# A change to a kernel

A Trainium2 kernel in raw Bass. Each change is traced through the code before it is run; then its result is given, and at the end why.

## The inputs

From the reference program:

~~~python
D_MODEL = 1024
BATCH = 1
SEQ = 2048
DEPTH = 1
DEC_BATCH = 8
DEC_SEQ = 8
PAST_LEN = 8192
PAGE_SIZE = 128
A_HEADS = 8
A_HEAD_DIM = 64
D_A = A_HEADS * A_HEAD_DIM
Q_BLOCK = 128
FORGET_BIAS = 3.0
B_HEADS = 4
B_KEY_DIM = 64
B_VAL_DIM = 128
D_BK = B_HEADS * B_KEY_DIM
D_B = B_HEADS * B_VAL_DIM
GLA_LOW_RANK = 16
GLA_TAU = 16.0
GLA_CHUNK = 64
D_C = D_MODEL // 2
CONV_W = 3
N_BRANCH = 3
EPS = 1e-6
SPLIT_SIZES = (D_A, D_A, D_A, A_HEADS, D_A,
               D_BK, D_BK, D_B, GLA_LOW_RANK, D_B,
               D_C, D_C, D_C, D_C,
               N_BRANCH * D_MODEL)
N_IN = sum(SPLIT_SIZES)
kernel_name = 'hybrid_fox_gla_shortconv_decode_step'
_drawn_inputs = setup_inputs
def setup_inputs(seed: int = 0) -> dict:
    key = jax.random.key(seed)
    ks = jax.random.split(key, 24)
    f32 = jnp.float32
    n_pages = PAST_LEN // PAGE_SIZE
    n_used = DEC_BATCH * n_pages
    n_pool = (n_used * 5) // 4
    def nrm(k, shape, s):
        return jax.random.normal(k, shape, f32) * s
    x_prompt = nrm(ks[0], (BATCH, SEQ, D_MODEL), 1.0)
    x_sample = nrm(ks[1], (DEC_BATCH, DEC_SEQ, D_MODEL), 1.0)
    cache_k = nrm(ks[2], (DEPTH, n_pool, PAGE_SIZE, A_HEADS, A_HEAD_DIM), 1.0)
    cache_v = nrm(ks[3], (DEPTH, n_pool, PAGE_SIZE, A_HEADS, A_HEAD_DIM), 1.0)
    cache_logf = jax.nn.log_sigmoid(FORGET_BIAS + nrm(ks[4], (DEPTH, n_pool, PAGE_SIZE, A_HEADS), 1.0))
    state_gla = nrm(ks[5], (DEPTH, DEC_BATCH, B_HEADS, B_KEY_DIM, B_VAL_DIM), 0.5)
    state_conv = nrm(ks[6], (DEPTH, DEC_BATCH, CONV_W - 1, D_C), 1.0)
    page_table = jax.random.permutation(ks[7], n_pool)[:n_used].reshape(DEC_BATCH, n_pages).astype(jnp.int32)
    g_norm = 1.0 + nrm(ks[8], (DEPTH, D_MODEL), 0.05)
    w_in = nrm(ks[9], (DEPTH, D_MODEL, N_IN), D_MODEL ** -0.5)
    b_forget = FORGET_BIAS + nrm(ks[10], (DEPTH, A_HEADS), 0.1)
    w_gla_up = nrm(ks[11], (DEPTH, GLA_LOW_RANK, D_BK), GLA_LOW_RANK ** -0.5)
    b_gla = nrm(ks[12], (DEPTH, D_BK), 0.01)
    g_gla = 1.0 + nrm(ks[13], (DEPTH, D_B), 0.05)
    conv_w = nrm(ks[14], (DEPTH, CONV_W, D_C), CONV_W ** -0.5)
    w_branch_a = nrm(ks[15], (DEPTH, D_A, D_MODEL), D_A ** -0.5)
    w_branch_b = nrm(ks[16], (DEPTH, D_B, D_MODEL), D_B ** -0.5)
    w_branch_c = nrm(ks[17], (DEPTH, D_C, D_MODEL), D_C ** -0.5)
    w_out = nrm(ks[18], (DEPTH, D_MODEL, D_MODEL), D_MODEL ** -0.5)
    g_final = 1.0 + nrm(ks[19], (D_MODEL,), 0.05)
    return {'x_prompt': x_prompt, 'x_sample': x_sample,
            'cache_k': cache_k, 'cache_v': cache_v, 'cache_logf': cache_logf,
            'state_gla': state_gla, 'state_conv': state_conv, 'page_table': page_table,
            'g_norm': g_norm, 'w_in': w_in, 'b_forget': b_forget, 'w_gla_up': w_gla_up,
            'b_gla': b_gla, 'g_gla': g_gla, 'conv_w': conv_w, 'w_branch_a': w_branch_a,
            'w_branch_b': w_branch_b, 'w_branch_c': w_branch_c, 'w_out': w_out, 'g_final': g_final}
def setup_inputs(seed=0):
    import zlib
    import numpy as np
    out = dict(_drawn_inputs(seed))
    spreads = {}
    factors = {'cache_logf': 5.088, 'b_gla': 8.0, 'g_gla': 3.897}
    for name, (base, spread) in spreads.items():
        noise = np.random.default_rng([zlib.crc32(name.encode()), seed]).standard_normal(out[name].shape)
        drawn = base * np.exp(spread * noise) if base else spread * noise
        out[name] = __import__('jax').numpy.asarray(drawn.astype(out[name].dtype))
    for name, factor in factors.items():
        out[name] = (out[name] * factor).astype(out[name].dtype)
    return out
~~~

## The kernel

This version passes the check below. Parts that the changes do not touch are left out, as marked.

~~~python
from contextlib import ExitStack
import concourse.bass as bass
from concourse import mybir
from concourse.alu_op_type import AluOpType as ALU
ACT = mybir.ActivationFunctionType
AX = mybir.AxisListType
F32 = mybir.dt.float32
F32R = mybir.dt.float32r
BF16 = mybir.dt.bfloat16
I32 = mybir.dt.int32
P = 128
D_MODEL = 1024
KC = D_MODEL // P
SEQ, DEC_BATCH, DEC_SEQ = 2048, 8, 8
# ... lines 15 to 35 left out
class Pool:
# ... lines 37 to 47 left out
    def sem(self, name):
        self.used.append(self.nc.alloc_semaphore(f"{self.phase}_{name}"))
# ... lines 50 to 103 left out
def wait_from(eng, sem, count):
    if not isinstance(count, int) or count > 0:
        eng.wait_ge(sem, count)
def project(nc, arena, x_all, g_norm, w_main, w_tail, h_ops, z, tail_t, kv_out, g_gla, conv_w, state_conv, ext_prompt, ext_sample,
# ... lines 108 to 116 left out
    LAST = TILES - 1
# ... lines 118 to 120 left out
    for j in range(len(PAIRED)):
        for f in range(PHASES):
            UNITS += [("mm", j, f, tp) for tp in range(HT)]
            if f in (0, 4):
                UNITS.append(("sa", j, f))
# ... lines 126 to 133 left out
        elif x[2] in OUT_TILE:
# ... lines 135 to 175 left out
    for j in range(len(PAIRED)):
        for f in range(PHASES):
            if (j, f) != (len(PAIRED) - 1, PHASES - 1):
                for k, tp in enumerate((2, 4, 6, 7)):
                    at = UNIT_OF["sa", j, f] if k == HK - 1 and f in (0, 4) else UNIT_OF["mm", j, f, tp]
                    SPLIT_AT.setdefault(at, []).append(slice_of(j, f, 0) + HK + k)
        for k in range(HK):
            SUMS_AT.setdefault(UNIT_OF["mm", j, 0, 1 + k], []).append(("t1", j, k))
            SUMS_AT.setdefault(UNIT_OF["mm", j, 1, (0, 1, 3, 5)[k]], []).append(("t24", j, k))
            SUMS_AT.setdefault(UNIT_OF["mm", j, 3, k], []).append(("t3", j, k))
            if j + 1 < len(PAIRED):
                for f, part in ((3, "r11"), (4, "r22"), (5, "r12"), (6, "r21")):
                    LOADS_AT.setdefault(UNIT_OF["mm", j, f, 2 + k], []).append((part, j + 1, k))
    PART = {"r11": (0, 0), "r12": (1, 0), "r21": (0, 1), "r22": (1, 1)}
    OPS = []
    for i in range(TILES):
        if i < HT:
            OPS.append([("ring", 0, i), ("ring", 1, i)])
        elif i == HT:
            OPS.append([("sample", n, None) for n in range(3)])
        else:
            tp = i - HT - 1
            OPS.append([("ring", 3, tp), ("ring", 6, tp), ("stage", 5, tp), ("stage", 2, tp), ("stage", 4, tp)])
    TURN = [[sum(map(len, OPS[:i])) + n for n in range(len(OPS[i]))] for i in range(TILES)]
    TURNS = sum(map(len, OPS))
    FIRST = 3
    def ring_at(i, n):
        return 2 * (i if i < HT else i - 1) + n
    def stage_at(i, n):
        return 3 * (i - HT - 1) + n - 2
    def unit_reading(q):
        i = q // 2
        return UNIT_OF["va", i if i < HT else i + 1]
    STREAM = 4 * HT
    STREAMED = [(j, f, tp) for j in range(len(PAIRED)) for f in range(PHASES) for tp in range(HT)]
# ... lines 211 to 221 stand in the diff
    HALVES = [P >> (i + 1) for i in range(7)]
    LEVELS = len(HALVES)
    S_HALVES = [h for h in HALVES if 2 * h <= DEC_SEQ]
    INV_TAU = 1.0 / GLA_TAU
    FORGET_STEP = {UNIT_OF["mm", 0, 2, 0] + 2 * i: i for i in range(7)}
    PADS = UNIT_OF["mm", 0, 1, 0]
    NEXT_LOADS = {UNIT_OF["mm", len(PAIRED) - 1, 3, 1] + 4 * i: i for i in range(6)}
    FN, FP = TILES * HEADS, PROMPT_TILES * HEADS
    KW = B_KEY
    with ExitStack() as stack:
        m = Pool(nc, stack, "prj")
        ident, gain, taps, cu, x_in, w_raw = arena.ident, arena.gain, arena.taps, arena.cu, arena.x_in, arena.w_raw
        gain_b = m.sb("gain_b", [P, D_B])
        sumsq = m.sb("sumsq", [P, TILES])
        log_ms = m.sb("log_ms", [P, TILES])
        rstd = m.sb("rstd", [P, TILES])
        eps = m.sb("eps", [P, 1])
        h_ring = m.sb("h_ring", [P, H_RING, 2, HK, P], F32R)
        hs = m.sb("hs", [P, 3, HK, 2, SAMPLE], F32R)
# ... lines 241 to 326 left out
        qE_ready, kE_ready, paired, kept = m.sem("qE_ready"), m.sem("kE_ready"), m.sem("paired"), m.sem("kept")
# ... lines 328 to 375 left out
                eng.wait_ge(act_final, GATE_OF[u] + 1)
            elif u in PROD_OF:
                eng.wait_ge(prod_final, PROD_OF[u] + 1)
            else:
                wait_evicted(eng, u)
        def wait_slot(eng, u):
            n = O_OF[u]
            if n >= Z_RING:
                eng.wait_ge(z_stored[n % Z_RING], STORED[OUT_UNITS[n - Z_RING]])
        def wait_stored(eng, b, t):
            u = UNIT_MAKING[b, t]
            eng.wait_ge(z_stored[O_OF[u] % Z_RING], STORED[u])
        def rows_of(t):
            return SAMPLE if t == LAST else P
        def out_of(u):
            return z_sb[0:rows_of(OUTS[u][1]), O_OF[u] % Z_RING]
        def halves_of(c):
            return S_HALVES if c == LAST else HALVES
        def half(hh):
# ... lines 395 to 400 stand in the diff
            return (LEVELS + 1) * c + i
        def operand_parts(i, n):
            kind = OPS[i][n][0]
            if kind == "ring":
                at = h_ring[:, ring_at(i, n) % H_RING]
                return at[:, 0], at[:, 1]
            if kind == "sample":
                return hs[:, n, :, 0], hs[:, n, :, 1]
            at = stage[stage_at(i, n) % STAGES].bitcast(F32R)
            return at[:, 0], at[:, 1]
        def turned_in(i, n):
            cols = SAMPLE if i == HT else P
            return turn_ps[TURN[i][n] % 3][:, 0:HK * cols].rearrange("p (k t) -> p k t", t=cols)
        def tail_cols(i):
            return SAMPLE if i == HT else P
        @block.gpsimd
        def _(pool):
            make_identity(pool, ident, zeroed, ident_ready)
# ... lines 419 to 479 left out
            def distance(c, i):
                n = turn_of_dec(c, i)
                halves = halves_of(c)
# ... lines 483 to 490 left out
            def scale_keys(c, i):
# ... lines 492 to 495 left out
                wait_from(pool, paired, level(c, i) - 1)
                pool.tensor_tensor(kE[:, level(c, i) % 2], kT[:], dec[:, n % 2], ALU.mult).then_inc(kE_ready, 1)
# ... lines 498 to 511 left out
                    pool.wait_ge(summed, summed_by(i, (0, 0, 0, 2)[n]))
                in0, in1, op = ((a21, a22, ALU.add), (a21, a11, ALU.subtract), (sums[0], a11, ALU.subtract),
                                (a12, sums[2], ALU.subtract))[n]
                pool.tensor_tensor(sums[n], in0, in1, op).then_inc(summed, 1)
            pool.wait_ge(tail_loaded, 16)
            pool.tensor_tensor(raw_t[:, 2 * HK:3 * HK], raw_t[:, HK:2 * HK], raw_t[:, 0:HK], ALU.subtract).then_inc(d_ready, 1)
            for k in range(HK):
                pool.wait_ge(va_loaded[0], 16 * HK)
                pool.wait_ge(wlo_ready, HK + k + 1)
                pool.tensor_tensor(raw2[:, 2, k], raw2[:, 2, k], raw2[:, 1, k], ALU.subtract).then_inc(d_ready, 1)
            for i in range(HT, TILES):
                for n in range(1 if i == HT else 4):
                    token_sum(i, n)
            pool.wait_ge(taps_loaded, 16)
            for u in range(len(UNITS)):
                for x in SUMS_AT.get(u, []):
                    weight_sum(*x)
                if u in FORGET_STEP and FORGET_STEP[u] == 0:
                    pool.wait_ge(x_ready, TILES)
# ... lines 531 to 541 stand in the diff
                        convolve(CONV_AT[u - 3 - j], j)
        @block.sync
        def _(sp):
            def load_x(i):
                if 2 <= i <= HT + 1:
                    sp.wait_ge(x_ready, i - 1)
                elif i >= 2:
                    sp.wait_ge(turned, TURN[i - 2][-1 if i - 2 == HT else 1] + 1)
                if i - 2 >= HT:
                    sp.wait_ge(summed, summed_by(i - 2, 3))
                t = ORDER[i]
                sp.dma_start(x_in[:, i % 2], x_all[t * P:(t + 1) * P, :]).then_inc(x_loaded[i % 2], 16)
            def load_part(part, j, k):
                if j >= 1:
                    if part == "r11":
                        sp.wait_ge(wlo_ready, split_count(j - 1, 3, k))
                        sp.wait_ge(t2_ready, (j - 1) * HK + k + 1)
                    elif part == "r22":
                        sp.wait_ge(wlo_ready, split_count(j - 1, 4, k))
# ... lines 561 to 639 left out
            def store_finals(u):
                for lag in (1, 2, 3):
                    v = u - lag
                    if v in OUTS and lag == (2 if v in GATE_OF else 3 if v in PROD_OF else 1):
# ... lines 644 to 654 left out
                sp.dma_start(ext_prompt[0:HALO], rows[0:HALO]).then_inc(pads_stored, 16)
                sp.dma_start(ext_sample[:, 0:HALO], state_conv.rearrange("l n w c -> (l n) w c")).then_inc(halo_stored, 16)
            def load_conv(t):
                n = rows_of(t)
                if t >= 1:
                    sp.wait_ge(yc_stored, 16 * t)
                if t == 0:
                    sp.wait_ge(pads_stored, 48)
                    sp.wait_ge(halo_stored, 16)
                    sp.wait_ge(turned, TURNS)
                wait_stored(sp, Z_CC, t)
                if 1 <= t < LAST:
                    wait_stored(sp, Z_CC, t - 1)
                wait_stored(sp, Z_GC, t)
                for i in range(CONV_W):
                    src = ext_sample[:, i:i + DEC_SEQ] if t == LAST else ext_prompt[t * P + i:(t + 1) * P + i, :]
                    sp.dma_start(cu[0:n, i], src).then_inc(conv_loaded, 16)
                sp.dma_start(cg[0:n], z[Z_GC, t * P:t * P + n, :]).then_inc(conv_loaded, 16)
            def store_conv(t):
# ... lines 674 to 680 stand in the diff
                    wait_stored(sp, Z_VB, c)
                    sp.wait_ge(tail_stored[i % 2], 16 * (i // 2 + 1))
                    sp.wait_ge(pads_stored, 48)
                    wait_from(sp, dots_done, c)
                    wait_from(sp, grown, c - 1)
# ... lines 686 to 692 stand in the diff
                    sp.wait_ge(turned, TURNS)
                    sp.wait_ge(summed, summed_by(LAST, 3))
                    sp.wait_ge(prod_final, len(PROD))
                    sp.wait_ge(fg_step, FG_LAST)
                    sp.wait_ge(fg_stored, 48)
                    view = state_gla.rearrange("l n (c h) k e -> (l n) c (h k) e", h=2)
                    for n in range(DEC_BATCH):
                        sp.dma_start(s_state[:, n], view[n].rearrange("c p e -> p c e")).then_inc(state_loaded, 16)
# ... lines 701 to 708 stand in the diff
            def forget(step):
                if step == 0:
                    for i in (LAST - 1, LAST):
                        sp.wait_ge(tail_stored[i % 2], 16 * (i // 2 + 1))
                    sp.wait_ge(x_ready, TILES)
                    sp.wait_ge(summed, summed_by(LAST, 3))
                    sp.wait_ge(turned, TURNS)
                    sp.wait_ge(pads_stored, 48)
                    sp.dma_start(arena.fg_logits_t[:], tail_t[0:HEADS, 0:SEQ]).then_inc(fg_loaded, 16)
                    sp.dma_start(arena.fg_logits_s[:], tail_t[0:HEADS, SEQ:ROWS]).then_inc(fg_loaded, 16)
                    sp.dma_start(arena.fg_bias[:], b_forget.rearrange("l n -> (l n)").partition_broadcast(P)).then_inc(fg_loaded, 16)
                elif step == 5:
                    lf = arena.fg_lf
                    sp.wait_ge(fg_step, 3)
                    sp.dma_start(logf.rearrange("(t p) h -> p t h", p=P), lf[:]).then_inc(fg_stored, 16)
                    sp.dma_start(logf_prompt.rearrange("l b (t p) h -> p (l b t) h", p=P), lf[:, 0:PROMPT_TILES]).then_inc(fg_stored, 16)
                    sp.dma_start(logf_sample.rearrange("l b s h -> (l b s) h"), lf[0:SAMPLE, PROMPT_TILES]).then_inc(fg_stored, 16)
            def load_next(i):
                sp.wait_ge(wlo_ready, split_count(len(PAIRED) - 1, 3, HK - 1))
# ... lines 728 to 755 left out
            for u in range(len(UNITS) + 3):
# ... lines 757 to 777 left out
                for x in LOADS_AT.get(u, []):
# ... lines 779 to 788 left out
                for c, step in CHUNK_STEP.get(u, []):
# ... lines 790 to 804 left out
        def _(act):
# ... lines 806 to 845 left out
            def evict(u):
# ... lines 847 to 860 left out
                elif OUTS.get(u, (0, 0))[1] == LAST:
# ... lines 862 to 869 left out
                r = rows_of(OUTS[u][1])
                src = out_of(u)
                act.wait_ge(dve_evicted, EVICTED[u])
                if u in GATE_OF:
                    dst = src
                else:
                    dst = sig[0:r, SILU_OF[u] % 2]
                    if SILU_OF[u] >= 2:
                        act.wait_ge(prod_final, PROD_OF[SILU[SILU_OF[u] - 2]] + 1)
                    else:
                        act.wait_ge(st_stored[0], 16 * len(range(0, 3 * HT, STAGES)))
                act.activation(dst, src, ACT.Exp, scale=-1.0).then_inc(sig_step, 1)
                act.wait_ge(sig_step, 2 * n + 1)
                act.activation(dst, dst, ACT.Ln, bias=1.0).then_inc(sig_step, 1)
                act.wait_ge(sig_step, 2 * n + 2)
                act.activation(dst, dst, ACT.Exp, scale=-1.0).then_inc(act_final if u in GATE_OF else sig_ready, 1)
            def move_tail(i):
                n = tail_cols(i)
                act.wait_ge(tail_done, i + 1)
# ... lines 889 to 895 stand in the diff
                    act.wait_ge(gla_turned, c + 1)
                    wait_from(act, cum_ready, c)
                    for pair in range(PAIRS):
                        last = act.activation(logit[:, pair], a_ps[:, 0, pair * P:(pair + 1) * P], ACT.Identity,
                                              bias=bias_b[:, pair:pair + 1])
                    last.then_inc(logit_ready, 1)
                    wait_from(act, qin_ready, c)
                    for hh in range(2):
                        src = g_ps[half(hh), 0:PAIRS * P].rearrange("p (c t) -> p c t", c=PAIRS)
                        last = act.mul(q_bd[half(hh), :, hh, :], src, KW ** -0.5)
                    last.then_inc(q_ready, 1)
                    act.wait_ge(logit_ready, c + 1)
                    act.activation(soft[:], logit[:], ACT.Abs).then_inc(soft_step, 1)
                    act.wait_ge(soft_step, 2 * c + 1)
# ... lines 910 to 916 stand in the diff
                    act.wait_ge(abs_done, level(c, i) + 1)
                    wait_from(act, qE_ready, level(c, i) - 1)
# ... lines 919 to 925 stand in the diff
                    act.activation(exp_b[:], cum[:], ACT.Exp, scale=INV_TAU).then_inc(expb_ready, 1)
                    act.wait_ge(apart, n + 1)
# ... lines 928 to 938 stand in the diff
            def gla_steps(u):
                for c, step in CHUNK_STEP.get(u, []):
                    gla(c, step)
            def forget(step):
                if step == 3:
                    act.wait_ge(fg_step, 1)
                    act.activation(arena.fg_mag[:], arena.fg_x[:].rearrange("p t h -> p (t h)"), ACT.Abs).then_inc(fg_exp, 1)
                    act.wait_ge(fg_exp, 1)
                    act.activation(arena.fg_mag[:], arena.fg_mag[:], ACT.Exp, scale=-1.0).then_inc(fg_exp, 1)
                    act.wait_ge(fg_exp, 2)
                    act.activation(arena.fg_soft[:], arena.fg_mag[:], ACT.Ln, bias=1.0).then_inc(fg_exp, 1)
            stats(0)
            for k in range(HK):
                split_first(0, k)
            for n in range(2):
                high(0, n)
            for k in range(HK):
                split_first(1, k)
# ... lines 957 to 962 left out
            for u in range(len(UNITS) + 1):
# ... lines 964 to 969 left out
                for s in SPLIT_AT.get(u, []):
                    split(s)
                for c, step in CHUNK_STEP.get(u, []):
# ... lines 973 to 986 left out
        def _(dve):
# ... lines 988 to 1045 left out
                if b == Z_CC:
                    dve.wait_ge(dve_evicted, EVICTED[u])
                    dve.tensor_tensor(dst, dst, aux[0:r, n % AUX_RING], ALU.mult).then_inc(prod_final, 1)
                    return
                s = sig[0:r, SILU_OF[u] % 2]
                dve.wait_ge(sig_ready, SILU_OF[u] + 1)
                if u in SCALED_OF:
                    dve.tensor_tensor(s, s, gain_b[0:r] if b == Z_GB else aux[0:r, n % AUX_RING], ALU.mult).then_inc(silu_step, 1)
                    dve.wait_ge(silu_step, SCALED_OF[u] + 1)
                dve.tensor_tensor(dst, dst, s, ALU.mult).then_inc(prod_final, 1)
            def add_tail(i):
                n = tail_cols(i)
                src, dst = tail_ps[i % 2], tail_sb[:, i % 2, 0:n]
                dve.wait_ge(tail_moved, i + 1)
                if i >= 2:
                    dve.wait_ge(tail_stored[i % 2], 16 * (i // 2))
                dve.tensor_tensor(dst, src[0:TAIL, n:2 * n], tail_half[:, i % 2, 0:n], ALU.add).then_inc(tail_step, 1)
                dve.wait_ge(tail_step, i + 1)
                dve.tensor_tensor(dst, src[0:TAIL, 0:n], dst, ALU.add).then_inc(tail_ready, 1)
            def keep(c, i):
                n = level(c, i)
                h = halves_of(c)[i]
                dve.wait_ge(paired, n + 1)
                dve.wait_ge(diag_done, c + 1)
                wait_from(dve, kept, n)
                mk = masks[:, HALVES.index(h)].bitcast(I32).rearrange("p (k a) -> p k a", a=h)
                dve.copy_predicated(later(att[:], h), mk.unsqueeze(1).broadcast_to([P, B_HEADS, P // (2 * h), h]),
                                    a_ps[:, n % 2].rearrange("p (c k a) -> p c k a", c=B_HEADS, a=h)).then_inc(kept, 1)
            def update(st, scale):
                for pair in range(PAIRS):
                    for hh in range(2):
                        at = (pair * 2 + hh) * B_VAL
                        last = dve.scalar_tensor_tensor(out=st[half(hh), pair], in0=st[half(hh), pair],
                                                        scalar=scale[half(hh), pair:pair + 1],
# ... lines 1080 to 1086 stand in the diff
                    dve.wait_ge(prod_final, len(PROD))
                    dve.memset(q_seq, 0.0).then_inc(gla_filled, 1)
                if step == 1:
                    dve.wait_ge(qkv_loaded, 48 * (c + 1))
                    dve.scalar_tensor_tensor(out=dots[:], in0=qk[:, 0:D_BK], scalar=KW ** -0.5, in1=qk[:, D_BK:2 * D_BK],
                                             op0=ALU.mult, op1=ALU.mult).then_inc(dots_done, 1)
                    dve.wait_ge(q_ready, c + 1)
                    wait_from(dve, kE_ready, level(c, 0))
                    dve.tensor_copy(kT[:], g_ps[:, PAIRS * P:].rearrange("p (c t) -> p c t", c=PAIRS)).then_inc(k_ready, 1)
                    dve.wait_ge(dots_done, c + 1)
                    dve.tensor_reduce(diag[:], dots[:].rearrange("p (h k) -> p h k", h=B_HEADS), AX.X, ALU.add).then_inc(diag_sum, 1)
                    wait_from(dve, o_done, c)
                    if c == LAST:
                        dve.memset(att[:], 0.0).then_inc(gla_filled, 1)
                        dve.wait_ge(gla_filled, GLA_FILLED + 2)
                    dve.wait_ge(diag_sum, c + 1)
                    dve.copy_predicated(att[:], ident[:].bitcast(I32).unsqueeze(1).broadcast_to([P, B_HEADS, P]),
                                        diag[:].unsqueeze(2).broadcast_to([P, B_HEADS, P])).then_inc(diag_done, 1)
                    dve.wait_ge(soft_ready, c + 1)
                    dve.tensor_scalar(logit[:], logit[:], 0.0, None, ALU.min).then_inc(log_step, 1)
                    dve.wait_ge(log_step, 2 * c + 1)
                    dve.tensor_tensor(logit[:], logit[:], soft[:], ALU.subtract).then_inc(log_step, 1)
                    dve.wait_ge(log_step, 2 * c + 2)
                    wait_from(dve, expb_ready, c)
                    wait_from(dve, apart, turn_of_dec(c, 0))
# ... lines 1112 to 1120 stand in the diff
                    wait_from(dve, paired, n - 1)
                    for hh in range(2):
                        last = dve.tensor_tensor(qE[half(hh), n % 2, :, hh, :].rearrange("p c (k a) -> p c k a", a=h),
# ... lines 1124 to 1130 stand in the diff
                        last = dve.tensor_tensor(q_in[half(hh), :, hh, :], q_bd[half(hh), :, hh, :], exp_b[half(hh)], ALU.mult)
                    last.then_inc(qin_ready, 1)
                    n = turn_of_dec(c, len(halves_of(c)))
# ... lines 1134 to 1149 stand in the diff
                    else:
                        dve.wait_ge(qin_ready, c + 1)
                        dve.wait_ge(ktok_ready, c + 1)
                    cols = slice(n * DEC_SEQ, (n + 1) * DEC_SEQ)
                    dve.tensor_copy(q_seq[:, n % 2, :, cols], q_in[:].rearrange("p c h t -> p (c h) t")[:, :, cols]).then_inc(qseq_ready, 1)
                    dve.tensor_scalar(k_seq[:, n % 2], k_tok[:], own[:, n:n + 1], None, ALU.mult).then_inc(kseq_ready, 1)
            def gla_steps(u):
                for c, step in CHUNK_STEP.get(u, []):
                    gla(c, step)
            def forget(step):
                if step == 3:
                    dve.wait_ge(fg_loaded, 48)
                    dve.wait_ge(fg_turned, 1)
                    dve.tensor_tensor(arena.fg_x[:], t_ps[:, 0, 0:FN].rearrange("p (t h) -> p t h", h=HEADS),
                                      arena.fg_bias[:].unsqueeze(1).broadcast_to([P, TILES, HEADS]), ALU.add).then_inc(fg_step, 1)
                    dve.wait_ge(fg_step, 1)
                    dve.tensor_scalar(arena.fg_low[:], arena.fg_x[:].rearrange("p t h -> p (t h)"), 0.0, None, ALU.min).then_inc(fg_step, 1)
                elif step == 4:
                    lf, before = arena.fg_lf, arena.fg_before
# ... lines 1169 to 1196 left out
            for u in range(len(UNITS) + 3):
                if u < TILES:
                    if u + 3 < TILES:
                        normalise(u + 3)
                    if u + 1 < TILES:
                        for n in range(FIRST, len(OPS[u + 1])):
                            low(u + 1, n)
                    if 1 <= u <= HK:
                        split_first(2, u - 1)
                if u == TILES:
                    dve.wait_ge(z_done, TILES)
                    dve.wait_ge(tail_done, TILES)
                    dve.wait_ge(squared, TILES)
                    for i in (LAST - 1, LAST):
                        dve.wait_ge(tail_stored[i % 2], 16 * (i // 2 + 1))
                    dve.wait_ge(st_stored[2], 16 * len(range(2, 3 * HT, STAGES)))
                    for x in (q_bd, q_in, state, att, qE):
                        dve.memset(x[:], 0.0).then_inc(gla_filled, 1)
                    dve.wait_ge(gla_filled, GLA_FILLED)
# ... lines 1216 to 1227 stand in the diff
                        for n in range(min(FIRST, len(OPS[u + 2]))):
                            low(u + 2, n)
        @block.tensor
        def _(pe):
            pe.wait_ge(ident_ready, 1)
            def turn(i, n):
                r = TURN[i][n]
                if i < HT:
                    pe.wait_ge(x_ready, i + 1)
                    src = xy[:, i, n]
                elif i == HT:
                    pe.wait_ge(x_ready, i + 1)
                    if n == 2:
                        pe.wait_ge(summed, summed_by(i, 0))
                    src = cu[0:SAMPLE, 0] if n == 2 else x_in[0:SAMPLE, i % 2, n * BLK:(n + 1) * BLK]
                elif n == 1:
                    pe.wait_ge(x_ready, i + 1)
                    src = x_in[:, i % 2, BLK:]
                else:
# ... lines 1247 to 1310 left out
                    mm = pe.matmul(out, h[:, 1, k], hi, start=False, stop=(k == HK - 1))
                    if k == HK - 1:
                        mm.then_inc(z_done, 1)
                    elif tp == HT - 1 and f not in (0, 4):
                        mm.then_inc(w_free, 1)
            def sample_unit(u):
                _, j, f = UNITS[u]
                out = z_ps[:, u % PS_RING]
                for part in range(2):
                    op = (2, 0)[part] if f == 4 else part
                    for k in range(HK):
                        s = slice_of(j, f + part, k)
                        hi, lo = w_hi[:, s % W_RING], w_lo[:, s % W_RING]
                        pe.wait_ge(wlo_ready, W_FIRST + s + 1)
                        both = hs[:, op, k].rearrange("p a t -> p (a t)")
                        pe.matmul(out, both, hi, start=(part == 0 and k == 0), stop=False, skip_group_check=True)
                        mm = pe.matmul(out[0:SAMPLE], hs[:, op, k, 0], lo, start=False, stop=(part == 1 and k == HK - 1),
                                       skip_group_check=True)
                        if part == 0:
# ... lines 1330 to 1336 stand in the diff
                    wait_from(pe, state_ready, c)
                    wait_from(pe, kept, level(c, 0))
                    for pair in range(PAIRS):
                        pe.matmul(a_ps[:, 0, pair * P:(pair + 1) * P], up[:, pair * P:(pair + 1) * P], low_t[:], start=True, stop=True)
# ... lines 1341 to 1347 stand in the diff
                    pe.wait_ge(logit_ready, c + 1)
                    wait_from(pe, kept, n)
                    for pair in range(PAIRS):
# ... lines 1351 to 1364 stand in the diff
                    for h in range(B_HEADS):
                        out = o_ps[:, h * B_VAL:(h + 1) * B_VAL]
                        mm = pe.matmul(out, att[:, h], v_in[:, c % 2, h * B_VAL:(h + 1) * B_VAL], start=(h == 0), stop=False,
                                       skip_group_check=True)
                        if c < LAST:
                            mm = pe.matmul(out, q_in[:, h // 2, h % 2], state[:, h // 2], start=False, stop=True,
# ... lines 1371 to 1381 stand in the diff
                    for h in range(B_HEADS):
                        mm = pe.matmul(o_ps[:, h * B_VAL:(h + 1) * B_VAL], q_seq[:, n % 2, h], s_state[:, n, h // 2], start=False,
                                       stop=(n == DEC_BATCH - 1), skip_group_check=True)
                    if n == DEC_BATCH - 1:
                        mm.then_inc(o_done, 1)
                    pe.wait_ge(kseq_ready, n + 1)
                    wait_from(pe, state_ready, LAST + n)
                    grow(k_seq[:, n % 2], c)
            def grow(k_op, c):
                for pair in range(PAIRS):
                    cols = slice(pair * 2 * B_VAL, (pair + 1) * 2 * B_VAL)
                    mm = pe.matmul(g_ps[:, cols], k_op[:, pair], v_in[:, c % 2, cols], start=True, stop=True)
                mm.then_inc(grown, 1)
            def forget(step):
                if step == 2:
                    pe.wait_ge(fg_loaded, 48)
                    pe.wait_ge(lo_ready, TURNS)
                    for t in range(TILES):
                        src = arena.fg_logits_t[:, t * P:(t + 1) * P] if t < PROMPT_TILES else arena.fg_logits_s[:]
# ... lines 1401 to 1412 left out
            for u in range(len(UNITS)):
# ... lines 1414 to 1428 left out
                for c, step in CHUNK_STEP.get(u, []):
# ... lines 1430 to 1432 left out
def attend_prompt(nc, arena, z, y_a, cache_logf, cache_k, page_table, decay_past):
# ... lines 1434 to 1441 left out
    N_MAX, N_FIN = len(MAX_OF), len(FIN)
    STEPS = HEADS * N_FIN
# ... lines 1444 to 1451 left out
    with ExitStack() as stack:
# ... lines 1453 to 1522 left out
        def all_steps(do):
# ... lines 1524 to 1533 left out
            for s in range(STEPS + LAG + BACK):
                h, n = divmod(s, N_FIN)
                if s < STEPS:
# ... lines 1537 to 1565 left out
                if LAG <= s < STEPS + LAG:
                    do.weigh(s - LAG)
                for do_it, done in ((do.take, s - LAG - TAKE), (do.turn_back, s - LAG - BACK)):
                    if 0 <= done < STEPS and done % N_FIN + 1 in FIN_END:
# ... lines 1570 to 1687 left out
        def _(act):
# ... lines 1689 to 1694 left out
            class ScalarPart(Part):
# ... lines 1696 to 1715 left out
                def score(self, s):
# ... lines 1717 to 1722 left out
                    if s == STEPS - 1:
# ... lines 1724 to 1934 left out
def attend_sample(nc, arena, z, cache_k, cache_v, logf, decay_past, y_a, o_gla, branch_a):
# ... lines 1936 to 1946 left out
    with ExitStack() as stack:
# ... lines 1948 to 2015 left out
        vhi_ready, vlo_ready, weighed, kept = m.sem("vhi_ready"), m.sem("vlo_ready"), m.sem("weighed"), m.sem("kept")
# ... lines 2017 to 2134 left out
        def _(act):
# ... lines 2136 to 2157 left out
            def exp(s):
# ... lines 2159 to 2164 left out
                if k > 0:
                    wait_from(act, kept, s - 1)
# ... lines 2167 to 2179 left out
            def divide_low(n):
                act.wait_ge(sum_step, 6 * n + 6)
                act.wait_ge(kept, (n + 1) * PER)
# ... lines 2183 to 2238 left out
        def _(dve):
# ... lines 2240 to 2281 left out
            def keep(s):
                dve.wait_ge(weighed, 2 * s + 2)
                wait_from(dve, kept, s)
                if first_seg(s):
                    wait_from(dve, o_ready, s // PER)
                    dve.tensor_copy(o_acc[:], o_ps[:, s % 2]).then_inc(kept, 1)
                else:
                    dve.wait_ge(alpha_done, s - s // PER)
                    dve.scalar_tensor_tensor(out=o_acc[:], in0=o_acc[:], scalar=alpha[:, s % 2:s % 2 + 1], in1=o_ps[:, s % 2],
                                             op0=ALU.mult, op1=ALU.add).then_inc(kept, 1)
# ... lines 2292 to 2308 left out
            def divide(n):
                dve.wait_ge(sum_step, 6 * n + 6)
                dve.wait_ge(kept, (n + 1) * PER)
# ... lines 2312 to 2324 left out
            for g in range(G + 7):
# ... lines 2326 to 2363 left out
                if not odd and is_seg((g - 6) // 2):
                    keep((g - 6) // 2)
# ... lines 2366 to 2377 left out
        def _(pe):
# ... lines 2379 to 2422 left out
            def weigh(w, half):
                s, slot = divmod(w, 2)
                if half == 0:
                    pe.wait_ge(plo_ready, w + 1)
                    if slot == 0:
                        wait_from(pe, kept, s - 1)
# ... lines 2429 to 2485 left out
    LAST = TILES - 1
# ... lines 2487 to 2896 left out
~~~

## The check

Each version is built for the chip and then run in the instruction-level simulator with its race detector on. The run must end, and the outputs must be finite and agree with the reference within bounds. A version can fail by a data race, a semaphore race, a deadlock, NaN or inf, wrong values, a read of memory that it has not written, or a refusal by the build. The simulator fills memory that was never written with NaN and refuses most reads of bytes that still belong to an earlier tile.

## Change 1, to the kernel above

~~~diff
--- before.py
+++ after.py
@@ -211,11 +211,11 @@
     def summed_by(i, n):
         return 1 if i == HT else 1 + 4 * (i - HT - 1) + n + 1
     OPEN = [u for u, x in enumerate(UNITS) if x[0] == "mm" and x[3] < HT - 1 and u >= UNIT_OF["mm", 0, 4, 2]]
-    PERIOD, BEHIND = 20, 5
+    PERIOD, BEHIND, STEPS = 20, 5, 10
     CHUNK_STEP = {}
     for c in range(TILES):
-        for step in range(-3, 14 if c < LAST else 14 + DEC_BATCH):
-            CHUNK_STEP.setdefault(OPEN[BEHIND + PERIOD * c + PERIOD * step // 14], []).append((c, step))
+        for step in range(-2, STEPS if c < LAST else 11 + DEC_BATCH):
+            CHUNK_STEP.setdefault(OPEN[BEHIND + PERIOD * c + PERIOD // STEPS * step], []).append((c, step))
     CONV_AT = {UNIT_OF["mm", 3, 0, 0] + 12 * i: i for i in range(TILES)}
     CONV_STEPS = 2 * CONV_W - 1
     PAIRS = B_HEADS // 2
@@ -395,6 +395,8 @@
             return slice(hh * KW, (hh + 1) * KW)
         def later(x, h):
             return x.rearrange("p c (k a) -> p c k a", a=2 * h)[:, :, :, h:2 * h]
+        def levels_at(c, step, lag):
+            return [i for i in (2 * (step - lag), 2 * (step - lag) + 1) if 0 <= i < len(halves_of(c))]
         def level(c, i):
             return LEVELS * c + i
         def turn_of_dec(c, i):
@@ -531,11 +533,11 @@
                     pool.affine_select(out=arena.fg_upto[:], in_=ones_i[:], compare_op=ALU.is_ge, fill=0.0, base=0,
                                        pattern=[[1, P]], channel_multiplier=-1).then_inc(fg_consts, 1)
                 for c, step in CHUNK_STEP.get(u, []):
-                    i = step - 2
-                    if 0 <= i < len(halves_of(c)):
+                    for i in levels_at(c, step, 2):
                         distance(c, i)
+                    for i in levels_at(c, step, 2):
                         scale_keys(c, i)
-                    elif step == 9:
+                    if step == 5:
                         distance(c, len(halves_of(c)))
                 for j in range(CONV_STEPS + 1):
                     if u - 3 - j in CONV_AT:
@@ -674,7 +676,7 @@
                 sp.wait_ge(yc_ready, t + 1)
                 sp.dma_start(y_c[t * P:t * P + rows_of(t), :], cg[0:rows_of(t)]).then_inc(yc_stored, 16)
             def gla(c, step):
-                if step == -3:
+                if step == -2:
                     rows = slice(c * P, (c + 1) * P)
                     i = ORDER.index(c)
                     wait_stored(sp, Z_QKB, c)
@@ -686,7 +688,7 @@
                     sp.dma_start(qk[:], z[Z_QKB, rows, :]).then_inc(qkv_loaded, 16)
                     sp.dma_start(v_in[:, c % 2], z[Z_VB, rows, :]).then_inc(qkv_loaded, 16)
                     sp.dma_start(low_t[:], tail_t[HEADS:TAIL, rows]).then_inc(qkv_loaded, 16)
-                if step == (12 if c < LAST else 12 + DEC_BATCH):
+                if step == (9 if c < LAST else 9 + DEC_BATCH):
                     sp.wait_ge(o_ready, c + 1)
                     sp.dma_start(o_gla[c * P:(c + 1) * P, :], o_sb[:]).then_inc(o_stored, 16)
                 if c == LAST and step == 0:
@@ -701,8 +703,8 @@
                     sp.wait_ge(state_ready, LAST)
                     view = gla_prompt.rearrange("l b (c h) k e -> (l b c) (h k) e", h=2)
                     sp.dma_start(view.rearrange("c p e -> p c e"), state[:]).then_inc(gla_stored, 16)
-                if c == LAST and step >= 14:
-                    n = step - 14
+                if c == LAST and step >= 11:
+                    n = step - 11
                     sp.wait_ge(state_ready, LAST + n + 1)
                     view = gla_sample.rearrange("l n (c h) k e -> (l n) c (h k) e", h=2)
                     sp.dma_start(view[n].rearrange("c p e -> p c e"), s_state[:, n]).then_inc(gla_stored, 16)
@@ -889,7 +891,6 @@
                 wait_from(act, tail_step, i - 1)
                 act.copy(tail_half[:, i % 2, 0:n], tail_ps[i % 2][32:32 + TAIL, 0:n]).then_inc(tail_moved, 1)
             def gla(c, step):
-                i = step - 2
                 if step == 1:
                     act.wait_ge(up_loaded, 32)
                     act.wait_ge(gla_filled, GLA_FILLED)
@@ -910,7 +911,7 @@
                     act.activation(soft[:], soft[:], ACT.Exp, scale=-1.0).then_inc(soft_step, 1)
                     act.wait_ge(soft_step, 2 * c + 2)
                     act.activation(soft[:], soft[:], ACT.Ln, bias=1.0).then_inc(soft_ready, 1)
-                elif 0 <= i < len(halves_of(c)):
+                for i in levels_at(c, step, 2):
                     n = turn_of_dec(c, i)
                     act.wait_ge(apart, n + 1)
                     act.activation(dist[:, n % 2], dist[:, n % 2], ACT.Abs).then_inc(abs_done, 1)
@@ -919,7 +920,7 @@
                     wait_from(act, kE_ready, level(c, i) - 1)
                     wait_from(act, kout_ready, c)
                     act.activation(dec[:, n % 2], dist[:, n % 2], ACT.Exp, scale=-INV_TAU).then_inc(dec_ready, 1)
-                elif step == 9:
+                if step == 5:
                     n = turn_of_dec(c, len(halves_of(c)))
                     wait_from(act, state_ready, c)
                     wait_from(act, qin_ready, c)
@@ -928,11 +929,11 @@
                     act.wait_ge(qE_ready, level(c, len(halves_of(c)) - 1))
                     act.wait_ge(kE_ready, level(c, len(halves_of(c)) - 1))
                     act.activation(dec[:, n % 2], dist[:, n % 2], ACT.Exp, scale=-INV_TAU).then_inc(dec_ready, 1)
-                elif step == 11:
+                elif step == 7:
                     act.wait_ge(k_turned, c + 1)
                     wait_from(act, grown, c)
                     act.copy(k_tok[:].rearrange("p c k -> p (c k)"), g_ps[:, 0:D_BK]).then_inc(ktok_ready, 1)
-                if step == (12 if c < LAST else 12 + DEC_BATCH):
+                if step == (9 if c < LAST else 9 + DEC_BATCH):
                     act.wait_ge(o_done, c + 1)
                     wait_from(act, o_stored, 16 * c)
                     act.copy(o_sb[:], o_ps[:]).then_inc(o_ready, 1)
@@ -1080,7 +1081,6 @@
                                                         in1=g_ps[half(hh), at:at + B_VAL], op0=ALU.mult, op1=ALU.add)
                 last.then_inc(state_ready, 1)
             def gla(c, step):
-                i = step - 2
                 if c == 0 and step == 1:
                     dve.wait_ge(pads_stored, 48)
                 if c == LAST and step == 1:
@@ -1112,9 +1112,7 @@
                     keep_x = keep_s if c == LAST else keep_p
                     dve.tensor_tensor_scan(cum[:].rearrange("p c t -> p (c t)"), keep_x[:], logit[:].rearrange("p c t -> p (c t)"),
                                            0.0, ALU.mult, ALU.add).then_inc(cum_ready, 1)
-                if 0 <= i - 2 < len(halves_of(c)):
-                    keep(c, i - 2)
-                if 0 <= i < len(halves_of(c)):
+                for i in levels_at(c, step, 2):
                     n, h = level(c, i), halves_of(c)[i]
                     dve.wait_ge(dec_ready, turn_of_dec(c, i) + 1)
                     dve.wait_ge(q_ready, c + 1)
@@ -1124,7 +1122,7 @@
                                                  later(q_bd[half(hh), :, hh, :], h),
                                                  later(dec[half(hh), turn_of_dec(c, i) % 2], h), ALU.mult)
                     last.then_inc(qE_ready, 1)
-                elif step == 9:
+                if step == 5:
                     dve.wait_ge(expb_ready, c + 1)
                     wait_from(dve, o_done, c)
                     for hh in range(2):
@@ -1134,16 +1132,16 @@
                     dve.wait_ge(dec_ready, n + 1)
                     wait_from(dve, k_turned, c)
                     dve.tensor_tensor(k_out[:], kT[:], dec[:, n % 2], ALU.mult).then_inc(kout_ready, 1)
-                if c < LAST and step == 13:
+                if c < LAST and step == 9:
                     dve.wait_ge(grown, c + 1)
                     dve.wait_ge(o_done, c + 1)
                     update(state, exp_b[:, :, P - 1])
-                if c == LAST and 13 <= step < 13 + DEC_BATCH:
-                    n = step - 13
+                if c == LAST and 10 <= step < 10 + DEC_BATCH:
+                    n = step - 10
                     dve.wait_ge(grown, LAST + n + 1)
                     update(s_state[:, n], exp_b[:, :, (n + 1) * DEC_SEQ - 1])
-                if c == LAST and 11 <= step < 11 + DEC_BATCH:
-                    n = step - 11
+                if c == LAST and 8 <= step < 8 + DEC_BATCH:
+                    n = step - 8
                     if n >= 2:
                         dve.wait_ge(grown, LAST + n - 1)
                         dve.memset(q_seq[:, n % 2, :, (n - 2) * DEC_SEQ:(n - 1) * DEC_SEQ], 0.0).then_inc(seq_cleared, 1)
@@ -1216,12 +1214,15 @@
                     dve.wait_ge(gla_consts, GLA_CONSTS)
                 for s in SPLIT_AT.get(u, []):
                     split(s)
-                gla_steps(u)
+                for c, step in CHUNK_STEP.get(u, []):
+                    for i in levels_at(c, step, 4):
+                        keep(c, i)
                 if u in FORGET_STEP:
                     forget(FORGET_STEP[u])
                 product(u - 2)
                 if u < len(UNITS):
                     evict(u)
+                gla_steps(u)
                 if u < TILES:
                     add_tail(u)
                     if u + 2 < TILES:
@@ -1330,7 +1331,6 @@
                             mm.then_inc(w_free, 1)
                 mm.then_inc(z_done, 1)
             def gla(c, step):
-                i = step - 3
                 if step == 0:
                     pe.wait_ge(up_loaded, 32)
                     pe.wait_ge(qkv_loaded, 48 * (c + 1))
@@ -1341,7 +1341,7 @@
                     for x in range(2 * PAIRS):
                         mm = pe.transpose(g_ps[:, x * P:(x + 1) * P], qk[:, x * P:(x + 1) * P], ident[:])
                     mm.then_inc(gla_turned, 1)
-                elif 0 <= i < len(halves_of(c)):
+                for i in levels_at(c, step, 3):
                     n = level(c, i)
                     pe.wait_ge(qE_ready, n + 1)
                     pe.wait_ge(kE_ready, n + 1)
@@ -1351,14 +1351,14 @@
                         mm = pe.matmul(a_ps[:, n % 2, pair * P:(pair + 1) * P], kE[:, n % 2, pair],
                                        qE[:, n % 2, pair].rearrange("p h t -> p (h t)"), start=True, stop=True)
                     mm.then_inc(paired, 1)
-                elif step == 10:
+                if step == 6:
                     pe.wait_ge(kout_ready, c + 1)
                     pe.wait_ge(q_ready, c + 1)
                     pe.wait_ge(k_ready, c + 1)
                     for pair in range(PAIRS):
                         mm = pe.transpose(g_ps[:, pair * P:(pair + 1) * P], k_out[:, pair], ident[:])
                     mm.then_inc(k_turned, 1)
-                elif step == 11:
+                elif step == 8:
                     pe.wait_ge(kept, level(c, len(halves_of(c)) - 1) + 1)
                     pe.wait_ge(qin_ready, c + 1)
                     wait_from(pe, o_ready, c)
@@ -1371,11 +1371,11 @@
                                            skip_group_check=True)
                     if c < LAST:
                         mm.then_inc(o_done, 1)
-                if c < LAST and step == 12:
+                if c < LAST and step == 8:
                     pe.wait_ge(ktok_ready, c + 1)
                     grow(k_tok[:], c)
-                if c == LAST and 12 <= step < 12 + DEC_BATCH:
-                    n = step - 12
+                if c == LAST and 9 <= step < 9 + DEC_BATCH:
+                    n = step - 9
                     pe.wait_ge(qseq_ready, n + 1)
                     if n == 0:
                         pe.wait_ge(state_loaded, 16 * DEC_BATCH)
~~~

### Trace

1. The diff in order.
- Schedule: `PERIOD, BEHIND, STEPS = 20, 5, 10`. A step now falls every 2 OPEN units; chunks run steps -2..9, the last chunk -2..18.
- New helper `levels_at(c, step, lag)`, giving up to two levels per step.
- Pool: two `distance` calls then two `scale_keys` (lag 2); the final distance moves from step 9 to 5 (`dist`, `kE`, `apart`, `kE_ready`).
- SP: load at -2, `o_gla` store at 9 or 17, sample state store at 11+.
- ACT: lag-2 loop over levels (`dist`, `dec`, `dec_ready`), final decay at 5, `k_tok` at 7, `o_sb` at 9 or 17.
- DVE: `keep` leaves `gla` and runs with lag 4 ahead of `product` and `evict`; qE loop at lag 2; step 9 becomes 5; updates at 9 and 10+; sequence copies at 8+; `gla_steps(u)` now follows `evict(u)`.
- PE: pair matmuls loop at lag 3 (`a_ps`, `paired`); k_out transpose at 6; output at 8; `grow` at 8; sample part at 9+.

2. Step positions. `OPEN[BEHIND + PERIOD * c + PERIOD // STEPS * step]` with c=0 gives step 2 at OPEN[9], step 3 at OPEN[11], step 4 at OPEN[13]. The earliest index is 5 - 4 = 1, so it is not negative. Chunk 1's step -2 falls on OPEN[21], which is also chunk 0's step 8. The first chunk's middle steps stand alone in their units.

3. Levels per step. With LEVELS = 7, `levels_at(0, 2, 2)` is [0, 1] and `levels_at(0, 3, 2)` is [2, 3]. The last of a prompt chunk, `levels_at(c, 5, 2)`, is [6], since 7 is cut. PE takes [0, 1] at step 3 and [6] at step 6. DVE keeps [0, 1] at step 4 and [6] at step 7. The last chunk has halves 4, 2, 1: levels [0, 1] and [2]. Every level is visited once, so the counts of `paired` and `kept` stay whole.

4. Pool and kE. `scale_keys` has `wait_from(pool, paired, level(c, i) - 1)` before writing `kE[:, level % 2]`. For levels 0 and 1 the counts are -1 and 0, so no wait is issued. Level 2 needs 1 (the matmul of level 0) and level 3 needs 2 (the matmul of level 1). That protects each of the two slots exactly. Most of `distance` is left out, so its own waits are not judged.

5. ACT and dec. For level i, ACT waits `qE_ready` and `kE_ready` at level - 1 before it writes `dec[:, n % 2]`. Level 2 needs 1 on each, meaning both readers of dec slot 0 are finished. Level 3 needs 2. Levels 0 and 1 supplied these at step 2. The slot is not overwritten early.

6. Could doubled levels overrun qE on DVE? The lines are `dve.wait_ge(dec_ready, turn_of_dec(c, i) + 1)`, `dve.wait_ge(q_ready, c + 1)`, `wait_from(dve, paired, n - 1)`, then the write of `qE[..., n % 2, ...]`.
- Step 2, n=0 and n=1: counts -1 and 0, no `paired` wait. `qE_ready` reaches 2.
- Step 3, n=2: waits `paired` >= 1, the matmul that read slot 0.
- Step 3, n=3: waits `paired` >= 2, the matmul of level 1.
No overrun. Progress, however, now depends on PE finishing level 1 while DVE stands in step 3.

7. Can PE finish level 1 by then? Its body for each level is `pe.wait_ge(qE_ready, n + 1)`, `pe.wait_ge(kE_ready, n + 1)`, `pe.wait_ge(logit_ready, c + 1)`, `wait_from(pe, kept, n)`, then the matmuls into `a_ps[:, n % 2]` and `paired` + 1. The diff leaves `wait_from(pe, kept, n)` untouched.
- PE step 3, n=0: `kept` >= 0 issues no wait. `paired` becomes 1.
- PE step 3, n=1: `kept` >= 1 is required. `keep` increments `kept` once per level, so the keep of level 0 must have completed.
Reuse of a slot by level n would need only level n - 2 kept, a count of n - 1. The printed count is one tighter, and the instruction obeys it.

8. Where does DVE run keep(0, 0)? Only in `for i in levels_at(c, step, 4): keep(c, i)`. At step 3 the candidates are -2 and -1, so nothing is kept. At step 4 they are 0 and 1. Step 4 is at OPEN[13], a later unit than OPEN[11]. In DVE program order the qE writes of levels 2 and 3, in `gla_steps` at OPEN[11], come before keep(0, 0).

9. Putting 6 to 8 together for chunk 0:
- DVE at OPEN[11], n=3: waits `paired` >= 2, value at most 1.
- PE at OPEN[11], n=1: waits `kept` >= 1, value 0.
- The only increment that raises `kept` to 1 stands in DVE's stream behind its blocked wait. The one that raises `paired` to 2 stands in PE's stream behind its blocked wait.
Can another engine supply either one? In the printed part `kept` is incremented by DVE in `keep` and `paired` by PE in the pair matmuls; the `kept` of `attend_sample` is made in a separate stack. The Trainium overview page says each engine has its own instruction stream and synchronises only through semaphores, and the Vector page counts waits as sequencer instructions in that stream; nothing lets DVE skip to a later keep. The cycle closes.

10. Was this cycle absent before? Formerly PE level i ran at step i + 3 and keep(i - 1) also ran at step i + 3, with DVE's keep placed before its qE write of level i + 1. That write waited `paired` >= i, supplied by PE at step i + 2. For i=1: keep(0) at step 4 precedes every DVE wait that needs level 1's matmul, since level 3's write is at step 5. So the old order has no such loop. Pairing two levels broke it by putting level 3's write ahead of keep(0).

11. Is there an escape if DVE stops earlier? It would stop only on another unmet wait, which is no better. For n=2 it passes once `paired` is 1. The dec of level 3 needs `qE_ready` and `kE_ready` at 2, already met at step 2, so nothing printed holds DVE short of the `paired` >= 2 wait.

12. Remaining places, briefly. `k_out` at step 5 and its transpose at step 6 keep their semaphores. `k_tok` is copied at 7, waiting `k_turned`. `grow` at 8 waits `ktok_ready`. `q_seq` clearing at n >= 2 waits `grown` LAST + n - 1, which PE raises behind the products that read that slot. In the last chunk PE step n + 9 and DVE update at n + 10 keep producer before consumer. No new operand shape, bank or buffer appears.

13. Weighing. The slots of `kE`, `qE` and `dec` stay guarded by waits, so the extra density gives no printed race. The cycle in step 9 is met in the first chunk, needs no particular timing, and rests on printed lines: `wait_from(pe, kept, n)`, `wait_from(dve, paired, n - 1)` and the lag-4 keep. The forecast is that DVE and PE stop on each other at chunk 0, step 3. What remains uncertain is only an earlier failure in left-out lines such as `distance`.

Verdict before the run: it deadlocks (chance of passing: 3 in 100).

### Result

The version deadlocked.

~~~text
DeadlockException: Deadlock detected!
simulate(): machine quiescent with 21 timeline(s) still parked — deadlock:
  core 0 I-13668: parked on SemWait { wait: SyncWait { sync_type: semaphore, id: 214, ant_name: Some("prj_kept"), wait_mode: sem_ge_imm, wait_value: Some(1), wait_reg: None }, receive_overhead_ns: 29 }
  core 0 I-1973: parked on SemWait { wait: SyncWait { sync_type: semaphore, id: 161, ant_name: Some("prj_z_done"), wait_mode: sem_ge_imm, wait_value: Some(67), wait_reg: None }, receive_overhead_ns: 0 }
  core 0 I-271: parked on SemWait { wait: SyncWait { sync_type: semaphore, id: 213, ant_name: Some("prj_paired"), wait_mode: sem_ge_imm, wait_value: Some(2), wait_reg: None }, receive_overhead_ns: 35 }
  core 0 I-4774: parked on SemWait { wait: SyncWait { sync_type: semaphore, id: 160, ant_name: Some("prj_w_free"), wait_mode: sem_ge_imm, wait_value: Some(18), wait_reg: None }, receive_overhead_ns: 8 }
[cut]
~~~

## Trying a fix

Steps 7 to 9 of the trace found it: the parked `prj_kept` wait for 1 is PE's `wait_from(pe, kept, n)` at level 1, and the parked `prj_paired` wait for 2 is DVE's (or Pool's) for level 3. Slot reuse needs only count n - 1.

~~~diff
--- before.py
+++ after.py
@@ -1347,5 +1347,5 @@
                     pe.wait_ge(kE_ready, n + 1)
                     pe.wait_ge(logit_ready, c + 1)
-                    wait_from(pe, kept, n)
+                    wait_from(pe, kept, n - 1)
                     for pair in range(PAIRS):
                         mm = pe.matmul(a_ps[:, n % 2, pair * P:(pair + 1) * P], kE[:, n % 2, pair],
~~~

Level 1 then needs no keep, so `paired` reaches 2 and step 3 ends. Level 3 needs `kept` 2, supplied at step 4 ahead of DVE's queries. Level n - 2 is kept before `a_ps[:, n % 2]` is rewritten, and `logit_ready` still guards slot 0. Consecutive `paired` increments now rest on PE's own order, as those of `z_done` do. The main risk is a second fault in the denser schedule or in left-out lines. Chance of passing: 83 in 100.

The patched version failed with a data race.

~~~text
PsumBankConflict: PSUM bank conflict (core 0): PE WRITE(prj_a_ps) and the earlier DVE READ(prj_a_ps) both use PSUM bank 5, partitions 0-31, and nothing orders them: the earlier instruction is DVE instruction #240 and engine PE is only synchronized with DVE instructions through #239. Two engines may not access one 2048-byte PSUM bank within the same 32-partition quadrant at the same time, reads included and whether or not their bytes overlap (here partitions 0-127 on DVE and 0-127 on PE): the bank is one single-ported RAM per partition and the hardware does not arbitrate. On trn2 the NEFF runs to completion and NRT reports TRAINIUM_NC_ERROR_TYPE_PSUM_COLLISION (NRT_EXEC_COMPLETED_WITH_ERR, code 1004), a colliding read can return corrupted data and a colliding Activation or DVE write is mostly dropped; measured for every pairing of a PE write, an Activation read or write and a DVE read or write in one block, clean across quadrants and across banks. Order the two with a semaphore wait, or put them on different banks. (neuron-cc's scheduler fences such pairs, in a pass concourse does not
~~~

### A second try, on top of the first

The deadlock is gone, but the first patch's premise was wrong, and step 7's with it. `keep` reads `a_ps[:, n % 2]` as 4 heads by P/2 queries: 256 fp32, 1024 bytes. Both halves, 2048 bytes, fit one bank, and the message puts PE's write and DVE's read in bank 5. With count n - 1, PE is synchronized through DVE #239 while the read is #240, likely `keep` of level n - 1. So `wait_from(pe, kept, n)` guards the bank and must return. The slip is then the change's lag of 4 for `keep`: matmul and keep must alternate, yet DVE writes `qE` of level 3, which needs `paired` 2, before keep(0, 0). The keep has to run at PE's own step, lag 3, and can stay where it stands, ahead of `evict(u)`.

~~~diff
--- before.py
+++ after.py
@@ -1216,5 +1216,5 @@
                     split(s)
                 for c, step in CHUNK_STEP.get(u, []):
-                    for i in levels_at(c, step, 4):
+                    for i in levels_at(c, step, 3):
                         keep(c, i)
                 if u in FORGET_STEP:
@@ -1347,5 +1347,5 @@
                     pe.wait_ge(kE_ready, n + 1)
                     pe.wait_ge(logit_ready, c + 1)
-                    wait_from(pe, kept, n - 1)
+                    wait_from(pe, kept, n)
                     for pair in range(PAIRS):
                         mm = pe.matmul(a_ps[:, n % 2, pair * P:(pair + 1) * P], kE[:, n % 2, pair],
~~~

At step 3 the order becomes PE level 0, keep 0, PE level 1, keep 1; `paired` is then 2 and the writes of levels 2 and 3 pass. Bank 5 never has both engines, and two levels per step remain. The keep precedes `evict(u)`, so either order of PE's unit and its chunk step works. The risk is a left-out split or PE wait that closes a loop within the unit, or a later hidden fault. Chance of passing: 84 in 100.

The patched version passed the check.

The run confirms that keep at lag 3 with `wait_from(pe, kept, n)` ends both the deadlock and the bank conflict; the patched version was not run on a chip. It cures the fault. It gives up the keep's extra step of lag. The second try's "matmul and keep must alternate" is too strong, and so is its "has to" for lag 3. The slots differ, so both matmuls of a step could come before both keeps, even at lag 4, if PE waited only for the keeps of earlier steps and the first keep waited for the step's last matmul. How splits and PE's unit waits fall was a guess at left-out lines.

## Why change 1 failed

Two rules bind the pair. A wait may not need a release that stands behind another engine's wait, if that wait in turn needs what the first engine does only after its own. And, by the Trainium PSUM page, PE may not write a bank in a quadrant that DVE is reading, whichever half of `a_ps` each one uses.

Before the change, `keep(0, 0)` ran at step 4, ahead of the level-3 qE write at step 5, and PE's wait for all earlier keeps kept the two engines apart in the bank.

A chip would hang in the deadlocked version too: by the overview page each engine runs its own stream and synchronises only through semaphores.

The trace in hindsight. The forecast was right, and by the true cause. Step 9 decided it, joining the two waits; steps 6 and 8 supplied the counts and the order. Step 7 gave PE's wait correctly as obeyed, but its remark that reuse needs only a count of n - 1 is true of the slot and not of the bank: the first try loosened the wait on that ground and met a bank conflict. The doubt in step 13 about an earlier failure in left-out lines such as `distance` is settled: the run got as far as these waits.

To carry over. When a change groups two pipeline levels into one step with double-buffered slots, list each engine's waits in stream order for the first two groups. Check that no wait needs a release which another engine issues only after a wait that the first engine can satisfy only past its own wait. A release behind a wait that is already satisfied, as keep 0 is behind the matmul of level 0, is harmless. Before loosening a wait that looks one count too tight, add up the bytes of the PSUM slots: two slots in one bank on the same partition quadrant need the engines kept apart, not just the slots.
